# A change to a kernel

A Trainium2 kernel in Tile. Each change is traced through the code before it is run; then its result is given, and at the end why.

## The inputs

From the reference program:

~~~python
D_MODEL = 2048
BATCH = 1
SEQ = 512
DEPTH = 1
N_META = 16
SB_HEADS = 8
SB_HEAD_DIM = D_MODEL // 16
SB_WIDTH = SB_HEADS * SB_HEAD_DIM
POOL_WINDOWS = (2, 4, 8, 16)
POOL_GROUPS = len(POOL_WINDOWS)
POOL_WIDTH = D_MODEL // 2
POOL_GROUP_DIM = POOL_WIDTH // POOL_GROUPS
Q_BLOCK = 128
RMS_EPS = 1e-6
IN_SIZES = (SB_WIDTH, SB_WIDTH, SB_WIDTH, SB_WIDTH, POOL_WIDTH, POOL_WIDTH, D_MODEL, D_MODEL)
IN_COLS = sum(IN_SIZES)
DEPTH_2 = 2
MIX_WIDTH = D_MODEL
EPS = 1e-6
BLOCK = 128
NEG = -1e30
SWA_WIDTH = MIX_WIDTH // 2
SWA_HEAD_DIM = 64
SWA_Q_HEADS = SWA_WIDTH // SWA_HEAD_DIM
SWA_KV_HEADS = 2
SWA_GROUP = SWA_Q_HEADS // SWA_KV_HEADS
WINDOW = 128
MLA_WIDTH = MIX_WIDTH - SWA_WIDTH
MLA_V_DIM = 128
MLA_HEADS = MLA_WIDTH // MLA_V_DIM
MLA_NOPE_DIM = 128
MLA_ROPE_DIM = 64
MLA_QK_DIM = MLA_NOPE_DIM + MLA_ROPE_DIM
Q_LORA_RANK = 384
KV_LORA_RANK = 256
ROPE_THETA = 10000.0
A_Q = SWA_Q_HEADS * SWA_HEAD_DIM
A_KV = SWA_KV_HEADS * SWA_HEAD_DIM
A_GATE = SWA_WIDTH
def setup_inputs(seed=0):
    out = dict(first_inputs(seed))
    for name, value in second_inputs(seed + 1).items():
        if name != "x":
            out[name + "_2"] = value
    return out
def setup_inputs(seed=0):
    import zlib
    import numpy as np
    out = dict(_drawn_inputs(seed))
    spreads = {}
    factors = {'meta_tokens': 2.995,
     'norm_gain': 5.166,
     'attn_norm_g_2': 7.321,
     'swa_sinks_2': 29.784,
     'q_a_norm_g_2': 8.0,
     'kv_a_norm_g_2': 8.0,
     'final_norm_g_2': 8.096}
    for name, (base, spread) in spreads.items():
        noise = np.random.default_rng([zlib.crc32(name.encode()), seed]).standard_normal(out[name].shape)
        drawn = base * np.exp(spread * noise) if base else spread * noise
        out[name] = __import__('jax').numpy.asarray(drawn.astype(out[name].dtype))
    for name, factor in factors.items():
        out[name] = (out[name] * factor).astype(out[name].dtype)
    return out
~~~

## The kernel

This version passes the check below. Parts that the changes do not touch are left out, as marked.

~~~python
import numpy as np
import concourse.bass as bass
import concourse.tile as tile
from concourse import mybir
F32 = mybir.dt.float32
F32R = mybir.dt.float32r
AF = mybir.ActivationFunctionType
ALU = mybir.AluOpType
AX = mybir.AxisListType
PSUM = bass.MemoryType.PSUM
DRAM = bass.MemoryType.DRAM
P = 128
D = 2048
KT = D // P
S = 512
META = 16
NT = S + META
EPS = 1e-6
UW = NT
CH = 1024
STAGE_BUFS = 3
H_BUFS = 3
L_BUFS = 3
AHEAD = 2
U_BUFS = 74
SIDE_BANKS = 5
STEP = 2500
C_ID, C_TRI, C_MASK, C_D, C_COS, C_SIN, C_END = 0, 128, 256, 384, 1152, 1664, 2176
V_NG, V_FG, V_G0, V_G1, V_FG2, V_PS, V_QA, V_KV, V_SK, V_END = 0, 16, 32, 48, 64, 80, 88, 94, 98, 130
ZC0 = [0, 112, 240, 368, 496]
ZW = [512, 400, 272, 144, 16]
ZN = [128, 128, 128, 128, 16]
def mmcost(n):
    return max(108.0, 216.0 * n / 512)
class Unit:
    def __init__(self, chunks, body):
        self.chunks = chunks
        self.body = body
class K:
    def __init__(self, nc, tc, ins, out):
        self.nc, self.tc, self.i, self.out = nc, tc, ins, out
        self.clock = 0.0
        self.gens = []
        self.side_live = 0
        self.hold = None
        self.held = []
    def U(self, name, dt=F32):
        return self.up.tile([P, UW], dt, tag="u", name=name)
    def UR(self, name):
        return self.U(name, F32R)
    def small(self, name):
        return self.smp.tile([P, 4], F32, tag="sm", name=name)
    def bank(self, name):
        return self.pp.tile([P, 512], F32, tag="b", name=name)
    def side_bank(self, name):
        self.side_live += 1
        return self.bank(name)
    def done(self, n=1):
        self.side_live -= n
    def start(self, gen, ready=0.0):
        g = [gen, self.clock + ready, 0, False]
        self.gens.append(g)
        return g
    def advance(self, g):
        try:
            cost, delay, need = next(g[0])
            self.clock += cost
            g[1] = self.clock + delay
            g[2] = need
        except StopIteration:
            g[3] = True
            self.gens.remove(g)
    def poll(self):
        for g in list(self.gens):
            if g[1] <= self.clock and self.side_live + g[2] <= SIDE_BANKS:
                self.advance(g)
        if self.held and self.hold[3]:
            self.release()
    def need(self, *gs):
        for g in gs:
            while not g[3]:
                if self.side_live + g[2] > SIDE_BANKS:
                    others = [x for x in self.gens if x is not g]
                    self.advance(others[0])
                else:
                    self.advance(g)
    def run(self, plan):
        self.chunks = [c for u in plan if isinstance(u, Unit) for c in u.chunks]
        self.ci = self.si = self.di = 0
        self.staged, self.split_w = {}, {}
        for u in plan:
            if isinstance(u, Unit):
                for cost in u.body():
                    self.clock += cost
                    self.poll()
            else:
                u()
    def fetch(self, n):
        while self.di < min(n, len(self.chunks), self.si + STAGE_BUFS):
            ap = self.chunks[self.di]
            half = isinstance(ap, tuple)
            ap = ap[0] if half else ap
            w = ap.shape[-1]
            t = self.wp.tile([P, CH], F32, tag="ws", bufs=STAGE_BUFS, name="ws")
            cuts = [0, 256, w] if self.di == 0 else [0, w]
            for a, b in zip(cuts, cuts[1:]):
                self.nc.sync.dma_start(t[:, a:b], ap[:, a:b])
            self.staged[self.di] = (t, w, half)
            self.di += 1
    def ahead(self, n):
        n = min(n, len(self.chunks))
        while self.si < n:
            self.fetch(self.si + 1)
            t, w, half = self.staged.pop(self.si)
            h = self.wp.tile([P, CH], F32R, tag="wh", bufs=H_BUFS, name="wh")
            if half:
                h3 = h.rearrange("p (k c) -> p k c", c=P)
                t3 = t[:, :w].rearrange("p (k c) -> p k c", c=64)
                self.nc.scalar.copy(h3[:, :, :64], t3)
                self.nc.vector.tensor_tensor(h3[:, :, 64:], t3, h3[:, :, :64].bitcast(F32), ALU.subtract)
                self.split_w[self.si] = (h, None)
                self.si += 1
                continue
            l = self.wp.tile([P, CH], F32R, tag="wl", bufs=L_BUFS, name="wl")
            cuts = [0, 256, w] if self.si == 0 else [0, w]
            for a, b in zip(cuts, cuts[1:]):
                self.nc.scalar.copy(h[:, a:b], t[:, a:b])
                self.nc.vector.tensor_tensor(l[:, a:b], t[:, a:b], h[:, a:b].bitcast(F32), ALU.subtract)
                if self.si == 0 and a == 0:
                    self.first()
            self.split_w[self.si] = (h, l)
            self.si += 1
    def chunk(self):
        self.ahead(self.ci + 1 + AHEAD)
        self.fetch(len(self.chunks))
        w = self.split_w.pop(self.ci)
        self.ci += 1
        return w
    def mm3(self, out, a, b, start, stop, skip=False):
        (ah, al), (bh, bl) = a, b
        mm = self.nc.tensor.matmul
        mm(out, ah, bh, start=start, stop=False, skip_group_check=skip)
        mm(out, ah, bl, start=False, stop=False, skip_group_check=skip)
        mm(out, al, bh, start=False, stop=stop, skip_group_check=skip)
    def low(self, l, src, h, eng=None):
        (eng or self.nc.vector).tensor_tensor(l, src, h.bitcast(F32), ALU.subtract)
    def split(self, h, l, src, eng=None):
        self.nc.scalar.copy(h, src)
        self.low(l, src, h, eng)
    def gemm(self, chunk, kts, rhs, outs, first, last, off=0, m=P, stride=None):
        st = stride or m
        wh, wl = chunk
        for n, kt in enumerate(kts):
            sl = slice(off + n * st, off + n * st + m)
            xh, xl = rhs[kt]
            a, z = first and n == 0, last and n == len(kts) - 1
            mm = self.nc.tensor.matmul
            for w, x, s, e in ((wh, xh, a, False), (wh, xl, False, False), (wl, xh, False, z)):
                for ps, lo, hi in outs:
                    mm(ps, w[:, sl], x[:, lo:hi], start=s, stop=e)
            if n % 2 == 1 or n == len(kts) - 1:
                yield (2 if n % 2 else 1) * 3 * sum(mmcost(hi - lo) for _, lo, hi in outs)
    def evacuate(self, f, b):
        if self.hold is not None and not self.hold[3]:
            self.held.append((f, b))
            if sum(len(x) if isinstance(x, list) else 1 for _, x in self.held) >= 6:
                self.release()
        else:
            f(b)
    def release(self):
        self.need(self.hold)
        self.hold = None
        for f, b in self.held:
            f(b)
        self.held.clear()
    def unit(self, src, rhs, evac, ntok=S, lo=0, kts=None, pre=None):
        nk = src.shape[-1] // P
        kts = kts or list(range(nk))
        chunks = [src[:, c:min(c + CH, nk * P)] for c in range(0, nk * P, CH)]
        def body():
            if pre:
                pre()
            if ntok <= 512:
                b = self.bank("pm")
                outs = [(b[:, :ntok], lo, lo + ntok)]
            else:
                h = ntok // 2
                b = [self.bank("pm"), self.bank("pm2")]
                outs = [(b[0][:, :h], lo, lo + h), (b[1][:, :h], lo + h, lo + ntok)]
            for c in range(len(chunks)):
                w = self.chunk()
                yield from self.gemm(w, kts[c * 8:c * 8 + 8], rhs, outs, c == 0, c == len(chunks) - 1)
            self.evacuate(evac, b)
        return Unit(chunks, body)
    def pair_unit(self, srcs, rhs, evacs, lo=0):
        chunks = [s[:, c * CH:c * CH + CH] for c in range(2) for s in srcs]
        def body():
            bs = [self.bank("pm") for _ in srcs]
            for c in range(2):
                for n, b in enumerate(bs):
                    w = self.chunk()
                    yield from self.gemm(w, list(range(c * 8, c * 8 + 8)), rhs, [(b[:, :S], lo, lo + S)], c == 0, c == 1)
                    if c == 1:
                        self.evacuate(evacs[n], b)
        return Unit(chunks, body)
    def rsqrt(self, ms, out, n, cost=0):
        nc = self.nc
        y = self.U("rsy")
        t = self.U("rst")
        nc.scalar.activation(y[:, :n], ms[:, :n], AF.Ln)
        nc.scalar.activation(y[:, :n], y[:, :n], AF.Exp, scale=-0.5)
        yield cost, 2500, 0
        nc.vector.tensor_tensor(t[:, :n], y[:, :n], y[:, :n], ALU.mult)
        nc.vector.scalar_tensor_tensor(t[:, :n], t[:, :n], -0.5, ms[:, :n], ALU.mult, ALU.mult)
        nc.vector.scalar_tensor_tensor(out[:, :n], t[:, :n], 1.5, y[:, :n], ALU.add, ALU.mult)
    def colsum(self, accs, n, name, ones=None):
        accs = accs if isinstance(accs, list) else [accs]
        pcs = [(0, n)] if n <= 512 else [(0, n // 2), (n // 2, n)]
        r = []
        for a, b in pcs:
            ps = self.side_bank(name)
            for x, acc in enumerate(accs):
                self.nc.tensor.matmul(ps[:, :b - a], self.ones if ones is None else ones, acc[:, a:b], start=x == 0, stop=x == len(accs) - 1)
            r.append((ps, a, b))
        return r
    def rms_gen(self, acc, n, nfeat, out, delay=8000, fast=False):
        ones = None
        if not fast:
            yield 0, delay, 0
            acc, ones = self.halves(acc, n), self.trir[:, P:]
            delay = 2500
        yield 0, delay, 2
        ms = self.U("ms")
        for ps, a, b in self.colsum(acc, n, "pms", ones):
            sc = 1.0 / nfeat if fast else -1.0 / nfeat
            self.nc.vector.tensor_scalar(ms[:, a:b], ps[:, :b - a], sc, EPS, ALU.mult, ALU.add)
            self.done()
        yield from self.rsqrt(ms, out, n, (4 if fast else 2) * mmcost(n))
    def halves(self, acc, n):
        h, l = self.UR("ach"), self.UR("acl")
        self.split(h[:, :n], l[:, :n], acc[:, :n])
        return [h, l]
    def addto(self, acc, src, n, first):
        if first:
            self.nc.gpsimd.tensor_copy(acc[:, :n], src[:, :n])
        else:
            self.nc.gpsimd.tensor_tensor(acc[:, :n], acc[:, :n], src[:, :n], ALU.add)
    def sigmoid_of(self, p, n=S):
        nc = self.nc
        e = self.U("sg")
        nc.vector.tensor_scalar(e[:, :n], p, -80.0, None, ALU.max)
        nc.scalar.activation(e[:, :n], e[:, :n], AF.Exp, scale=-1.0)
        nc.scalar.activation(e[:, :n], e[:, :n], AF.Ln, bias=1.0)
        nc.scalar.activation(e[:, :n], e[:, :n], AF.Exp, scale=-1.0)
        return e
    def build(self):
        nc, tc, i = self.nc, self.tc, self.i
        with tc.tile_pool(name="cst", bufs=1) as cp, tc.tile_pool(name="wp", bufs=1, reuse_waits="tile") as self.wp, \
                tc.tile_pool(name="up", bufs=U_BUFS, reuse_waits="tile") as self.up, \
                tc.tile_pool(name="smp", bufs=16, reuse_waits="tile") as self.smp, \
                tc.tile_pool(name="pp", bufs=8, space=PSUM, reuse_waits="tile") as self.pp, \
                tc.tile_pool(name="dp", bufs=1, space=DRAM) as self.dp, tc.manual_schedule():
            nc.scalar.preload_act_table_set("natural_log_exp_and_others")
            self.vec = cp.tile([P, V_END], F32, name="vec")
            self.cst = cp.tile([P, C_END], F32, name="cst")
# ... lines 266 to 269 left out
            self.ones = cp.tile([P, P], F32, name="ones")
            nc.vector.memset(self.ones, 1.0)
            self.trir = cp.tile([P, 2 * P], F32R, name="trir")
            self.rsb = cp.tile([P, NT], F32, name="rsb")
            self.rsq = cp.tile([P, S], F32, name="rsq")
            self.rs1 = cp.tile([P, S], F32, name="rs1")
            self.v4 = [cp.tile([16, 2, P], F32R, name=f"v4_{n}") for n in range(2)]
            self.xs = [self.dp.tile([KT, P, S], F32, name=f"xs{n}") for n in range(2)]
# ... lines 278 to 281 left out
            self.run(plan)
    def vcol(self, base, n):
        return self.vec[:, base + n:base + n + 1]
    def block1(self, plan):
# ... lines 286 to 288 left out
        def load():
            acc = [self.U("acc0"), self.U("acc1")]
            xts = []
            for kt in range(KT):
                if kt in (1, 8, 12):
                    self.fetch((1, 8, 12).index(kt) + 1)
# ... lines 295 to 299 left out
            def scale_x():
                kt = len(self.X)
                xt = xts[kt]
                h, l = self.UR("xh"), self.UR("xl")
                g = self.vcol(V_NG, kt)
                nc.scalar.activation(h, xt, AF.Copy, scale=g)
                nc.vector.scalar_tensor_tensor(l, xt, g, h.bitcast(F32), ALU.mult, ALU.subtract)
                self.X.append((h, l))
            self.first = scale_x
            for n in range(3):
                self.ahead(n + 1)
                while len(self.X) < (8, 12, KT)[n]:
                    scale_x()
            def sums():
                nc.sync.dma_start(self.cst, i["cst"])
                for kt in range(KT):
                    sq = self.U("sq")
                    nc.scalar.activation(sq, xts[kt], AF.Square)
                    a, e = acc[kt % 2], (nc.gpsimd, nc.vector)[kt % 2]
                    if kt < 2:
                        e.tensor_copy(a, sq)
                    else:
                        e.tensor_tensor(a, a, sq, ALU.add)
                    if kt % 2:
                        yield 0, 1000, 0
                nc.scalar.copy(self.trir[:, :P], self.cst[:, C_TRI:C_TRI + P])
                nc.vector.tensor_scalar(self.trir[:, P:], self.ones, -1.0, None, ALU.mult)
                yield from self.rms_gen(acc, NT, D, self.rsb, 5000, True)
                nc.vector.tensor_scalar(self.rsq, self.rsb[:, META:], P ** -0.5, None, ALU.mult)
            self.hold = self.start(sums(), 15000)
        X = self.X
        hd = [dict() for _ in range(8)]
        self.oa = []
        def wt(n):
            return i["w_in"][n]
        def ev_gate(d, key):
            def f(b):
                p, gs = self.U("p"), self.U("gs")
                nc.vector.tensor_tensor(p[:, :S], b, self.rsb[:, META:], ALU.mult)
                e = self.sigmoid_of(p[:, :S])
                nc.gpsimd.tensor_tensor(gs[:, :S], p[:, :S], e[:, :S], ALU.mult)
                d[key] = gs
            return f
        def ev_q(d):
            def f(b):
                q, h, l = self.U("q"), self.UR("qh"), self.UR("ql")
                nc.vector.tensor_tensor(q[:, :S], b, self.rsq, ALU.mult)
                self.split(h[:, :S], l[:, :S], q[:, :S])
                d["q"] = (h, l)
            return f
        def full(b, name):
            t = self.U(name)
            h = NT // 2
            for n in range(2):
                nc.vector.tensor_tensor(t[:, n * h:n * h + h], b[n][:, :h], self.rsb[:, n * h:n * h + h], ALU.mult)
            return t
        def ev_k(d):
            def f(b):
                t, h, l = full(b, "k"), self.UR("kh"), self.UR("kl")
                self.split(h, l, t, nc.gpsimd)
                d["k"] = (h, l)
                self.start(self.stick(d))
            return f
        def ev_v(d):
            def f(b):
                d["v"] = full(b, "v")
            return f
        plan.append(load)
        for h in range(8):
            d = hd[h]
            d["n"] = h
            if h:
                plan.append(self.unit(wt(24 + h), X, ev_gate(d, "gs"), lo=META))
                plan.append(self.unit(wt(h), X, ev_q(d), lo=META))
            else:
                plan.append(self.pair_unit([wt(24), wt(0)], X, [ev_gate(d, "gs"), ev_q(d)], lo=META))
            plan.append(self.unit(wt(16 + h), X, ev_v(d), ntok=NT))
            plan.append(self.unit(wt(8 + h), X, ev_k(d), ntok=NT))
        merged = [None] * KT
        sm = {}
        def ev_m(n):
            def f(b):
                p = self.U("p")
                nc.vector.tensor_tensor(p[:, :S], b, self.rsb[:, META:], ALU.mult)
                sm[n] = self.sigmoid_of(p[:, :S])
            return f
        def ev_ya(n):
            def f(b):
                merged[n] = self.U("mg")
                nc.vector.tensor_tensor(merged[n][:, :S], b, sm.pop(n)[:, :S], ALU.mult)
            return f
        LAG = 4
        drain = lambda: self.need(*list(self.gens))
        for n in range(KT + LAG):
            if n < KT:
                plan.append(self.unit(wt(48 + n), X, ev_m(n), lo=META))
            if n == LAG - 1:
                plan.append(drain)
            if n >= LAG - 1 and n - LAG + 1 < KT:
                plan.append(self.unit(i["w_au"][n - LAG + 1], self.oa, ev_ya(n - LAG + 1)))
        self.op = []
        us, gps, ug = {}, {}, {}
        def ev_u(t):
            def f(b):
                u = full(b, "uf")
                g = t // 2
                w = 2 << g
                cur, k = u, 1
                while k < w:
                    nx = self.U("win")
                    lo = META - w + 2 * k
                    nc.gpsimd.tensor_tensor(nx[:, lo:], cur[:, lo:], cur[:, lo - k:NT - k], ALU.add)
                    cur, k = nx, 2 * k
                def rest():
                    yield 0, 1300 * (g + 1) + 500, 0
                    pl = self.U("pl")
                    nc.vector.scalar_tensor_tensor(pl[:, :S], cur[:, META:], 1.0 / w, u[:, META:], ALU.mult, ALU.subtract)
                    h, l = self.UR("plh"), self.UR("pll")
                    self.split(h[:, :S], l[:, :S], pl[:, :S])
                    us[t] = (h, l)
                ug[t] = self.start(rest())
            return f
        def mix(g):
            chunks = [i["w_pl"][g]]
            def body():
                w = self.chunk()
                self.need(ug.pop(2 * g), ug.pop(2 * g + 1))
                rhs = [us.pop(2 * g), us.pop(2 * g + 1)]
                for e in range(2):
                    b = self.bank("pm")
                    yield from self.gemm(w, [0, 1], rhs, [(b, 0, S)], True, True, off=e * P, stride=2 * P)
                    t = 2 * g + e
                    o, h, l = self.U("opf"), self.UR("oph"), self.UR("opl")
                    nc.vector.scalar_tensor_tensor(o[:, :S], b, self.vcol(V_PS, t), gps.pop(t)[:, :S], ALU.mult, ALU.mult)
                    self.split(h[:, :S], l[:, :S], o[:, :S])
                    self.op.append((h, l))
# ... lines 436 to 444 left out
        plan.append(self.unit(wt(64), X, ev_m(0), lo=META))
        plan.append(mix(3))
        ms = []
        def fold(n):
            t = merged[n]
            h, l = self.UR("mh"), self.UR("ml")
            self.split(h[:, :S], l[:, :S], t[:, :S], nc.gpsimd if n % 2 else None)
            ms.append((h, l))
            merged[n] = None
        def ev_yp(n):
            def f(b):
                t = self.U("yp")
                nc.vector.tensor_tensor(t[:, :S], b, sm.pop(n)[:, :S], ALU.mult)
                nc.gpsimd.tensor_tensor(merged[n][:, :S], merged[n][:, :S], t[:, :S], ALU.add)
                if n >= KT - 2:
                    self.need(st["fold"])
                    fold(n)
            return f
# ... lines 463 to 466 left out
        def start_fold():
            X.clear()
            def folds():
                for n in range(KT - 2):
                    fold(n)
                    yield 0, 600, 0
            st["fold"] = self.start(folds())
# ... lines 474 to 476 left out
        acc = {}
        def ev_out(n):
            def f(b):
                if n == 0:
                    self.op.clear()
                    acc[0], acc[1] = self.U("acc1"), self.U("acc2")
                xr, hs, fg = xres.pop(n), self.U("hs"), self.U("fgx")
                nc.vector.tensor_tensor(hs[:, :S], b, xr[:, :S], ALU.add)
                nc.scalar.activation(fg[:, :S], hs[:, :S], AF.Copy, scale=self.vcol(V_FG, n))
                nc.sync.dma_start(self.xs[0][n], fg[:, :S])
                h, l = self.UR("xh"), self.UR("xl")
                g = self.vcol(V_G0, n)
                nc.scalar.activation(h[:, :S], fg[:, :S], AF.Copy, scale=g)
                nc.vector.scalar_tensor_tensor(l[:, :S], fg[:, :S], g, h[:, :S].bitcast(F32), ALU.mult, ALU.subtract)
                for a, t in ((0, hs), (1, fg)):
                    sq = self.U("sq")
                    nc.scalar.activation(sq[:, :S], t[:, :S], AF.Square)
                    self.addto(acc[a], sq, S, n == 0)
                self.X.append((h, l))
            return f
        xres = {}
        def pre_x(n):
            def f():
                xres[n] = self.U("xr")
                nc.sync.dma_start(xres[n][:, :S], i["xT"][n][:, META:])
            return f
        for n in range(KT):
            plan.append(self.unit(i["w_out"][n], ms, ev_out(n), pre=pre_x(n)))
        def rms2():
            ms.clear()
            self.norm = self.hold = self.start(self.rms_both(acc))
        plan.append(rms2)
    def rms_both(self, acc):
        nc = self.nc
        yield 0, 6000, 0
# ... lines 512 to 528 left out
    def stick(self, d):
# ... lines 530 to 547 left out
        rest = [self.UR("sph"), self.UR("spl")], [self.UR("ah"), self.UR("al")], [self.UR("ch"), self.UR("cl")]
        off = {2: 0, 3: 272, 4: 416}
        def place(which, b):
            if b >= 2:
                return [t[:ZN[b], off[b]:off[b] + ZW[b]] for t in rest[which]]
            return [t[:, :ZW[b]] for t in (self.UR("sh"), self.UR("sl"))]
        def mask(t, b):
            dw = min(112 if b == 0 else P, ZW[b])
            base = META if b == 0 else 0
            nc.gpsimd.affine_select(t[:ZN[b], :dw], t[:ZN[b], :dw], [[1, dw]], ALU.is_gt, 0.0, base=base, channel_multiplier=-1)
        def scores(b):
            nb, w, c0 = ZN[b], ZW[b], ZC0[b]
            z[b] = self.side_bank("z")
            o = z[b][:nb, :w]
            ks, qs = slice(b * P, b * P + nb), slice(c0, S)
            self.mm3(o, (k[0][:, ks], k[1][:, ks]), (q[0][:, qs], q[1][:, qs]), True, True, True)
            a = spa[b] = self.U("spa")[:nb, :w]
            nc.scalar.activation(a, o, AF.Abs)
            nc.scalar.activation(a, a, AF.Exp, scale=-1.0)
            nc.scalar.activation(a, a, AF.Ln, bias=1.0)
            return 3 * mmcost(w)
        def soft(b):
            nb, w = ZN[b], ZW[b]
            s = spf[b] = spa.pop(b)
            nc.vector.scalar_tensor_tensor(s, z[b][:nb, :w], 0.0, s, ALU.max, ALU.add)
            mask(s, b)
            return 0
        def halves(b):
            s = spf[b]
            sp[b] = place(0, b)
            self.split(sp[b][0], sp[b][1], s, nc.gpsimd if b < 2 else None)
            if b == 4:
                cum[4] = sp[4]
            elif b:
                n2 = ZN[b + 1]
                nc.gpsimd.tensor_tensor(s[:n2, P:], s[:n2, P:], spf.pop(b + 1), ALU.add)
            return 0
        def later(b):
            cum[b] = place(2, b)
            self.split(cum[b][0], cum[b][1], spf[b])
            return 0
        def weights(b):
# ... lines 590 to 595 left out
            for t, b2, lhs in parts:
                lo = ZC0[b2] - ZC0[b]
                for x in range(2):
                    mm(o[:nb, lo:lo + ZW[b2]], lhs, t[x], start=False, stop=b2 == b and x == 1, skip_group_check=True)
                    c += mmcost(ZW[b2])
            a = af[b] = self.U("af")[:nb, :w]
# ... lines 602 to 607 left out
        def probs(b):
            am[b] = place(1, b)
            self.split(am[b][0], am[b][1], af.pop(b))
            return 0
        W, Z = weights, scores
        for ops, need in (
            (((Z, 4), (Z, 3)), 1),
            (((soft, 4), (soft, 3), (Z, 2)), 1),
# ... lines 616 to 624 left out
        ):
            c = 0
            for f, b in ops:
                c += f(b)
            yield c, STEP, need
        k = q = None
        yield 0, 1500, 1
        spf.clear()
        rest[0].clear()
        rest[2].clear()
        o = self.side_bank("o")
        c = 0
        for n, (x, y) in enumerate(((0, 0), (0, 1), (1, 0))):
            for b in range(5):
                vv = v4[:, x] if b == 4 else (vh, vl)[x][:, b * P:b * P + P]
                mm(o[:, ZC0[b]:S], vv, am[b][y], start=n == 0 and b == 0, stop=n == 2 and b == 4, skip_group_check=True)
                c += mmcost(ZW[b])
        t, h, l = self.U("of"), self.UR("oh"), self.UR("ol")
        nc.vector.tensor_tensor(t[:, :S], o, d.pop("gs")[:, :S], ALU.mult)
        self.done()
        yield c, 1500, 0
        self.split(h[:, :S], l[:, :S], t[:, :S])
        self.oa.append((h, l))
    def layer(self, plan, l):
        nc, i = self.nc, self.i
        X = self.X
        w2 = i["w_in_2"][l]
        st = {}
        def rs_ready():
            if self.norm is not None:
                self.need(self.norm)
                self.norm = None
                nc.vector.tensor_scalar(self.rsq, self.rsb[:, :S], 64 ** -0.5, None, ALU.mult)
        def scaled(b, name, rs=None):
            rs_ready()
            t = self.U(name)
            nc.vector.tensor_tensor(t[:, :S], b, (self.rsb if rs is None else rs)[:, :S], ALU.mult)
            return t
        def ev_ka(b):
            t = scaled(b, "kf")
            st["K"] = []
            for kv in range(2):
                hh, ll = self.UR("khh"), self.UR("kll")
                src = t[64 * kv:64 * kv + 64, :S]
                own, oth = slice(64 * kv, 64 * kv + 64), slice(64 - 64 * kv, 128 - 64 * kv)
                nc.scalar.copy(hh[own, :S], src)
                nc.scalar.copy(hh[oth, :S], src)
                self.low(ll[own, :S], src, hh[own, :S])
                self.low(ll[oth, :S], src, hh[own, :S])
                st["K"].append((hh, ll))
        def ev_va(b):
            st["gv"] = self.start(va_gen(scaled(b, "vf")))
# ... lines 677 to 692 left out
        def stack(t):
            sa, sb = self.UR("sa"), self.UR("sb")
            nc.scalar.copy(sa[:64, :S], t[:64, :S])
            nc.scalar.copy(sb[64:, :S], t[64:, :S])
            self.low(sa[64:, :S], t[:64, :S], sa[:64, :S])
            self.low(sb[:64, :S], t[64:, :S], sb[64:, :S])
            return sa, sb
        qs = {}
        self.ya = ya = []
        def ev_qa(n):
            def f(b):
                qs[n] = stack(scaled(b, "qf", self.rsq))
            return f
        def gate(b):
            p, gs = scaled(b, "p"), self.U("gs")
            e = self.sigmoid_of(p[:, :S])
            nc.gpsimd.tensor_tensor(gs[:, :S], p[:, :S], e[:, :S], ALU.mult)
            return gs
        def ev_ga(n):
            def f(b):
                self.need(st["gv"])
                self.swa_last = self.start(self.swa(l, n, qs.pop(n), gate(b), st["K"][n // 4], st["V"][n // 4], ya), 3000)
            return f
        plan.append(self.pair_unit([w2[8], w2[9]], X, [ev_ka, ev_va]))
        for n in range(8):
            plan.append(self.unit(w2[n], X, ev_qa(n)))
            plan.append(self.unit(w2[10 + n], X, ev_ga(n)))
        cf = {"q": [], "k": []}
        cn = {"q": [], "k": []}
        accs = {}
        def ev_c(key, n, last):
            def f(b):
                t = scaled(b, "cf")
                if n == 0:
                    accs[key] = self.U("cacc")
                sq = self.U("sq")
                nc.scalar.activation(sq[:, :S], t[:, :S], AF.Square)
                self.addto(accs[key], sq, S, n == 0)
                cf[key].append(t)
                if last:
                    st["g" + key] = self.start(norm_c(key))
            return f
        def norm_c(key):
            rc = self.U("rc")
            nf = len(cf[key])
            yield from self.rms_gen(accs.pop(key), S, nf * P, rc, 4000)
            if key == "q":
                nc.vector.tensor_scalar(rc[:, :S], rc[:, :S], 192 ** -0.5, None, ALU.mult)
            base = V_QA + 3 * l if key == "q" else V_KV + 2 * l
            for n in range(nf):
                t = cf[key][n]
                h, lo = self.UR("cnh"), self.UR("cnl")
                nc.vector.scalar_tensor_tensor(t[:, :S], t[:, :S], self.vcol(base, n), rc[:, :S], ALU.mult, ALU.mult)
                self.split(h[:, :S], lo[:, :S], t[:, :S])
                cn[key].append((h, lo))
            cf[key].clear()
            yield 0, 0, 0
        def rope(x, n, use):
            t1, t2 = self.U("rp1"), self.U("rp2")
            yield 0, 800, 0
            nc.gpsimd.tensor_tensor(t1[:n, :S], x[:n, :S], self.cos[:n], ALU.mult)
            for a in range(0, n, 32):
                o = a + 32 if a % 64 == 0 else a - 32
                nc.vector.tensor_tensor(t2[o:o + 32, :S], x[a:a + 32, :S], self.sin[a:a + 32], ALU.mult)
            yield 0, 2500, 0
            nc.gpsimd.tensor_tensor(t1[:n, :S], t1[:n, :S], t2[:n, :S], ALU.add)
            yield 0, 1500, 0
            use(t1)
        def kr_unit():
            src = i["w_kr"][l]
            chunks = [(src[:, :512],), (src[:, 512:],)]
            def body():
                b = self.bank("pm")
                for c in range(2):
                    w = self.chunk()[0]
                    for n in range(8):
                        for p in range(2):
                            mm = nc.tensor.matmul
                            mm(b, w[:, n * P:n * P + P], X[8 * c + n][p][:, :S], start=c + n + p == 0, stop=c + n + p == 9)
                        yield 2 * mmcost(S)
                rs_ready()
                x, t = self.U("krf"), self.U("krt")
                nc.scalar.copy(t[:64, :S], b[64:])
                nc.vector.tensor_tensor(x[:64, :S], b[:64], t[:64, :S], ALU.add)
                nc.vector.tensor_tensor(x[:64, :S], x[:64, :S], self.rsb[:64, :S], ALU.mult)
                def use(r):
                    h, lo = self.UR("krh"), self.UR("krl")
                    nc.scalar.copy(h[:64, :S], r[:64, :S])
                    nc.scalar.copy(h[64:, :S], r[:64, :S])
                    self.low(lo[:64, :S], r[:64, :S], h[:64, :S])
                    self.low(lo[64:, :S], r[:64, :S], h[:64, :S])
                    st["KR"] = (h, lo)
                st["gr"] = self.start(rope(x, 64, use))
            return Unit(chunks, body)
        for n in range(3):
            plan.append(self.unit(w2[18 + n], X, ev_c("q", n, n == 2)))
        for n in range(2):
            plan.append(self.unit(w2[21 + n], X, ev_c("k", n, n == 1)))
        plan.append(kr_unit())
        gb = {}
        def ev_gb(n):
            def f(b):
                gb[n] = gate(b)
            return f
        for n in range(8):
            plan.append(self.unit(w2[23 + n], X, ev_gb(n)))
        self.yb = yb = {}
        pr = {}
        def head(h):
            hh, ll = self.UR("mh"), self.UR("ml")
            def f(b):
                nc.scalar.copy(hh[:, :S], b)
                self.low(ll[:, :S], b, hh[:, :S])
            return (hh, ll), f
        def proj(n):
            w = i["w_mla"][l, n]
            chunks = [w[:, 0:768], w[:, 768:1536], w[:, 1536:2176]]
            def body():
                if n == 0:
                    self.need(st["gq"], st["gk"], st["gr"])
                cq, ck = cn["q"], cn["k"]
                d = {}
                pr[n] = d
                c = self.chunk()
                b = self.bank("pm")
                yield from self.gemm(c, [0, 1, 2], cq, [(b, 0, S)], True, True)
                x = self.U("qrf")
                nc.scalar.copy(x[:, :S], b)
                def use(r):
                    d["qr"] = stack(r)
                d["gr"] = self.start(rope(x, P, use))
                b = self.bank("pm")
                d["qn0"], f = head(0)
                yield from self.gemm(c, [0, 1, 2], cq, [(b, 0, S)], True, True, off=384)
                f(b)
                c = self.chunk()
                b = self.bank("pm")
                d["kn0"], f = head(0)
                yield from self.gemm(c, [0, 1], ck, [(b, 0, S)], True, True, off=512)
                f(b)
                vs = []
                for half in range(2):
                    b = self.bank("pm")
                    for t in range(2):
                        ts = slice((2 * half + t) * P, (2 * half + t) * P + P)
                        for kt in range(2):
                            ws = slice(kt * 256, kt * 256 + 256)
                            self.mm3(b[:, t * 256:t * 256 + 256], (ck[kt][0][:, ts], ck[kt][1][:, ts]),
                                     (c[0][:, ws], c[1][:, ws]), kt == 0, kt == 1)
                        yield 6 * 109
                    pv, f = head(0)
                    f(b)
                    vs.append(pv)
                d["v"] = vs
                self.start(self.mla(l, 2 * n, d, st["KR"], gb.pop(2 * n), yb), 8000)
                c = self.chunk()
                b = self.bank("pm")
                d["qn1"], f = head(1)
                yield from self.gemm(c, [0, 1, 2], cq, [(b, 0, S)], True, True)
                f(b)
                b = self.bank("pm")
                d["kn1"], f = head(1)
                yield from self.gemm(c, [0, 1], ck, [(b, 0, S)], True, True, off=384)
                f(b)
                self.start(self.mla(l, 2 * n + 1, d, st["KR"], gb.pop(2 * n + 1), yb), 8000)
                if n == 3:
                    cn["q"].clear()
                    cn["k"].clear()
            return Unit(chunks, body)
        part = {}
        def ev_wa(n):
            def f(b):
                xr = xres.pop(n)
                part[n] = self.U("part")
                nc.vector.tensor_tensor(part[n][:, :S], b, xr[:, :S], ALU.add)
            return f
        xres = {}
        def pre_x(n):
            def f():
                for j in ([0, 1] if n == 0 else [n + 1] if n + 1 < KT else []):
                    xr = xres[j] = self.U("xr")
                    nc.sync.dma_start(xr[:, :S], self.xs[l][j])
                    if l == 0:
                        nc.gpsimd.tensor_tensor(xr[:, :S], xr[:, :S], self.rs1, ALU.mult)
            return f
        def clear_x():
            self.need(self.swa_last)
            X.clear()
            st.pop("K")
            st.pop("V")
        plan.append(clear_x)
        wo = i["w_out_2"][l]
        at = {0: [0], 3: [1], 7: [2], 10: [3]}
        for n in range(KT):
            for p in at.get(n, []):
                plan.append(proj(p))
            plan.append(self.unit(wo[n][:, :CH], ya, ev_wa(n), pre=pre_x(n)))
        ybl = []
        def drain():
            ya.clear()
            self.need(*list(self.gens))
            ybl.extend(yb[n] for n in range(8))
            yb.clear()
        plan.append(drain)
        acc = {}
        def ev_wb(n):
            def f(b):
                if n == 0:
                    acc[0] = self.U("xacc")
                x = self.U("x1")
                nc.vector.tensor_tensor(x[:, :S], b, part.pop(n)[:, :S], ALU.add)
                sq = self.U("sq")
                nc.scalar.activation(sq[:, :S], x[:, :S], AF.Square)
                self.addto(acc[0], sq, S, n == 0)
                nc.sync.dma_start(self.xs[1][n], x[:, :S])
                h, lo = self.UR("xh"), self.UR("xl")
                g = self.vcol(V_G1, n)
                nc.scalar.activation(h[:, :S], x[:, :S], AF.Copy, scale=g)
                nc.vector.scalar_tensor_tensor(lo[:, :S], x[:, :S], g, h[:, :S].bitcast(F32), ALU.mult, ALU.subtract)
                X.append((h, lo))
            return f
        if l == 0:
            for n in range(KT):
                plan.append(self.unit(wo[n][:, CH:], ybl, ev_wb(n)))
            def end():
                ybl.clear()
                self.norm = self.hold = self.start(self.rms_gen(acc.pop(0), S, D, self.rsb))
            plan.append(end)
            return
        H = S // 2
        xg = {}
        def ev_last(n, t):
            def f(b):
                if n == 0:
                    acc[t] = [self.U("xacc")]
                x, sq = self.U("x2"), self.U("sq")
                if n % 2 == 0:
                    xg[n // 2, t] = self.U("xg")
                nc.vector.tensor_tensor(x[:, :H], b[:, :H], part[n][:, t * H:t * H + H], ALU.add)
                def rest():
                    yield 0, 1200, 0
                    nc.scalar.activation(sq[:, :H], x[:, :H], AF.Square)
                    if n < KT - 1:
                        self.addto(acc[t][0], sq, H, n == 0)
                    else:
                        acc[t].append(sq)
                    nc.scalar.activation(xg[n // 2, t][:, n % 2 * H:n % 2 * H + H], x[:, :H], AF.Copy, scale=self.vcol(V_FG2, n))
                g = self.start(rest())
                if n == KT - 1:
                    self.need(g)
                    g = self.start(finish(t))
                    if t:
                        self.need(g)
            return f
        def store(t, n, x):
            dst = self.out[2 * n:2 * n + 2].rearrange("a p c -> p a c")[:, :, t * H:t * H + H]
            (nc.sync, nc.scalar)[n % 2].dma_start(dst, x[:, :S].rearrange("p (a c) -> p a c", a=2))
        def finish(t):
            rs = self.U("rsl")
            late = []
            yield from self.rms_gen(acc.pop(t), H, D, rs, 5000, True)
            for n in range(KT // 2):
                x = xg.pop((n, t))
                x3 = x[:, :S].rearrange("p (a c) -> p a c", a=2)
                eng = nc.gpsimd if n % 3 == 1 else nc.vector
                eng.tensor_tensor(x3, x3, rs[:, :H].unsqueeze(1).to_broadcast([P, 2, H]), ALU.mult)
                late.append((n, x))
                if len(late) > 1 or t:
                    store(t, *late.pop(0))
                yield 0, 2600, 0
            for x in late:
                store(t, *x)
        for t in range(2):
            for n in range(KT):
                plan.append(self.unit(wo[n][:, CH:], ybl, ev_last(n, t), ntok=H, lo=t * H))
    def swa(self, l, n, S2, gs, kk, vv, ya):
        nc = self.nc
        mm = nc.tensor.matmul
        ps, pr = {}, {}
        D0 = self.cst[:, C_D:C_D + 512]
        D1 = self.cst[:, C_D + 256:C_D + 768]
        for a in range(2):
            yield 0, 0, 2
            hd = 2 * n + a
            slope = 2.0 ** (-8.0 * (hd + 1) / 16)
            s = [self.side_bank("s0"), self.side_bank("s1")]
            for qb in range(4):
                k0 = max(0, P * (qb - 1))
                o = s[qb // 2][:, (qb % 2) * 256:(qb % 2) * 256 + 256]
                q = S2[a][:, qb * P:qb * P + P]
                mm(o, q, kk[0][:, k0:k0 + 256], start=True, stop=False)
                mm(o, q, kk[1][:, k0:k0 + 256], start=False, stop=True)
            pb = [self.U("p0"), self.U("p1")]
            m, sm, es = self.small("m"), self.small("sm"), self.small("es")
            sink = self.vcol(V_SK, 16 * l + hd)
            for c in range(2):
                nc.vector.scalar_tensor_tensor(pb[c][:, :S], (D0, D1)[c], -slope, s[c], ALU.mult, ALU.add)
                nc.vector.tensor_reduce(m[:, 2 * c:2 * c + 2], pb[c][:, :S].rearrange("p (a b) -> p a b", a=2), AX.X, ALU.max)
            nc.vector.tensor_scalar(m, m, sink, -1.0, ALU.max, ALU.mult)
            self.done(2)
            yield 8 * 109, 3000, 0
            for qb in range(4):
                t = pb[qb // 2][:, (qb % 2) * 256:(qb % 2) * 256 + 256]
                nc.scalar.activation(t, t, AF.Exp, bias=m[:, qb:qb + 1], accum_out=sm[:, qb:qb + 1])
            nc.scalar.activation(es, m, AF.Exp, bias=sink)
            yield 0, 2000, 0
            nc.vector.tensor_tensor(sm, sm, es, ALU.add)
            nc.vector.reciprocal(sm, sm)
            for qb in range(4):
                t = pb[qb // 2][:, (qb % 2) * 256:(qb % 2) * 256 + 256]
                nc.gpsimd.tensor_scalar(t, t, sm[:, qb:qb + 1], 1.0, ALU.mult, ALU.mult)
            pr[a] = pb
        S2 = None
        yield 0, 3000, 2
        pt = {}
        for a in range(2):
            t = [self.side_bank("t0"), self.side_bank("t1")]
            pb = pr.pop(a)
            def tr(kb, qb):
                half = 0 if qb == kb + 1 or kb == 0 and qb == 0 else 1
                c = (kb % 2) * 256 + (qb - kb) * P
                s = (qb % 2) * 256 + half * P
                nc.tensor.transpose(t[kb // 2][:, c:c + P], pb[qb // 2][:, s:s + P], self.ident)
            pt[a] = []
# ... lines 1017 to 1028 left out
        y, h, lo = self.U("yf"), self.UR("yh"), self.UR("yl")
        t = self.U("yt")
        os = [self.side_bank("o0"), self.side_bank("o1")]
        for a in range(2):
            o = os[a]
            for x, (kb, q) in enumerate((kb, q) for kb in range(4) for q in range(2)):
                w = 256 if kb < 3 else P
                c = (kb % 2) * 256
                mm(o[:, kb * P:kb * P + w], vv[:, kb * P:kb * P + P], pt[a][kb // 2][q][:, c:c + w],
                   start=x == 0, stop=x == 7, skip_group_check=True)
            r, r2 = slice(64 * a, 64 * a + 64), slice(64 - 64 * a, 128 - 64 * a)
            nc.scalar.copy(t[r, :S], o[r2])
            nc.vector.tensor_tensor(y[r, :S], o[r], t[r, :S], ALU.add)
        nc.gpsimd.tensor_tensor(y[:, :S], y[:, :S], gs[:, :S], ALU.mult)
        self.done(2)
        yield 16 * 109, 4000, 0
        self.split(h[:, :S], lo[:, :S], y[:, :S], nc.gpsimd)
        ya.append((h, lo))
    def mla(self, l, hd, d, kr, gs, yb):
# ... lines 1048 to 1051 left out
        yield 0, 0, 3
        self.need(d["gr"])
        qn, kn, qr = d[f"qn{a}"], d[f"kn{a}"], d["qr"][a]
        s = [self.side_bank("s") for _ in range(3)]
# ... lines 1056 to 1067 left out
        for qb in (3, 2, 0, 1):
# ... lines 1069 to 1071 left out
            dg = o[:, w - P:]
            nc.vector.tensor_tensor(dg, dg, self.maskneg, ALU.add)
            nc.vector.tensor_reduce(ms[:, qb:qb + 1], o, AX.X, ALU.max, negate=True)
        yield c, 3000, 0
        for qb in (3, 2, 0, 1):
# ... lines 1077 to 1088 left out
        for qb in (3, 2, 0, 1):
            bk, c0 = place[qb]
            t = pb[bk][:, c0:c0 + (qb + 1) * P]
            nc.gpsimd.tensor_scalar(t, t, sm[:, qb:qb + 1], 1.0, ALU.mult, ALU.mult)
        yield 0, 5000, 3
        where = {0: (0, 0), 1: (1, 0), 3: (1, 384), 2: (2, 0)}
# ... lines 1095 to 1112 left out
        for x in range(3):
            v, p = ((0, 0), (0, 1), (1, 0))[x]
            for kb in range(4):
# ... lines 1116 to 1119 left out
                mm(o[:, kb * P:], vt[:, vc:vc + P], pt[n][p][:, c0:c0 + w],
                   start=x == 0 and kb == 0, stop=x == 2 and kb == 3, skip_group_check=True)
                c += mmcost(w)
        y, h, lo = self.U("yf"), self.UR("yh"), self.UR("yl")
        nc.vector.tensor_tensor(y[:, :S], o, gs[:, :S], ALU.mult)
        self.done()
        yield c, 1500, 0
        self.split(h[:, :S], lo[:, :S], y[:, :S], nc.gpsimd)
        yb[hd] = (h, lo)
def layouts(v):
    c = np.ascontiguousarray
    f = np.float32
    def coltiles(w, n):
        k = w.shape[0] // P
        return c(w[:, :n * P].reshape(k, P, n, P).transpose(2, 1, 0, 3).reshape(n, P, k * P))
    def cols(g):
        return g.reshape(-1, P).T
    a = {}
    hs = np.concatenate([v["meta_tokens"], v["x"][0]], axis=0)
    a["xT"] = c(hs.T.reshape(KT, P, NT))
    a["w_in"] = coltiles(v["w_in"][0], 80)
    a["w_au"] = coltiles(v["w_attn_up"][0], 16)
# ... lines 1142 to 1146 left out
    a["w_in_2"] = np.stack([coltiles(full[l], 31) for l in range(2)])
    a["w_kr"] = c(w2[:, :, 2944:3008].reshape(2, KT, P, 64).transpose(0, 2, 1, 3).reshape(2, P, KT * 64))
    a["w_out_2"] = np.stack([coltiles(v["w_out_2"][l], 16) for l in range(2)])
    qb = v["w_q_b_2"].reshape(2, 3, P, 8, 192)
# ... lines 1151 to 1180 left out
    k[:, C_COS:C_COS + S] = np.tile(cs, (4, 1))
# ... lines 1182 to 1184 left out
def kernel(**inputs):
    import concourse.bacc as bacc
    from concourse.bass_utils import run_bass_kernel_spmd
    arrays = layouts({n: np.asarray(t) for n, t in inputs.items()})
    nc = bacc.Bacc("TRN2", target_bir_lowering=False, num_devices=1)
    ins = {n: nc.dram_tensor(n, t.shape, mybir.dt.from_np(t.dtype), kind="ExternalInput").ap() for n, t in arrays.items()}
    out = nc.dram_tensor("out", (KT, P, S), F32, kind="ExternalOutput").ap()
    with tile.TileContext(nc) as tc:
        K(nc, tc, ins, out).build()
    res = run_bass_kernel_spmd(nc, [arrays], core_ids=[0])
    o = res.results[0]["out"].reshape(D, S)
    return np.ascontiguousarray(o.T).reshape(1, S, D)
~~~

## The check

Each version is built for the chip and then run in the instruction-level simulator with its race detector on. The run must end, and the outputs must be finite and agree with the reference within bounds. A version can fail by a data race, a semaphore race, a deadlock, NaN or inf, wrong values, a read of memory that it has not written, or a refusal by the build. The simulator fills memory that was never written with NaN and refuses most reads of bytes that still belong to an earlier tile. Tile gives a tile its slot at its first write; tiles of one tag take their slots in the order in which the code first writes them, while other ready work may be reordered; a deadlock over slots is found when the kernel is built.

## Change 1, to the kernel above

~~~diff
--- before.py
+++ after.py
@@ -19,10 +19,10 @@
 UW = NT
 CH = 1024
 STAGE_BUFS = 3
-H_BUFS = 3
-L_BUFS = 3
-AHEAD = 2
-U_BUFS = 74
+H_BUFS = 4
+L_BUFS = 4
+AHEAD = 3
+U_BUFS = 70
 SIDE_BANKS = 5
 STEP = 2500
 C_ID, C_TRI, C_MASK, C_D, C_COS, C_SIN, C_END = 0, 128, 256, 384, 1152, 1664, 2176
@@ -920,37 +920,42 @@
             plan.append(end)
             return
         H = S // 2
-        xg = {}
-        def ev_last(n, t):
+        NL = H_BUFS
+        xg, kept = {}, {}
+        def ev_last(n, lo, hi):
             def f(b):
                 if n == 0:
-                    acc[t] = [self.U("xacc")]
+                    acc[0] = self.U("xacc")
+                w = hi - lo
                 x, sq = self.U("x2"), self.U("sq")
-                if n % 2 == 0:
-                    xg[n // 2, t] = self.U("xg")
-                nc.vector.tensor_tensor(x[:, :H], b[:, :H], part[n][:, t * H:t * H + H], ALU.add)
+                nc.vector.tensor_tensor(x[:, :w], b[:, :w], part[n][:, lo:hi], ALU.add)
                 def rest():
                     yield 0, 1200, 0
-                    nc.scalar.activation(sq[:, :H], x[:, :H], AF.Square)
-                    if n < KT - 1:
-                        self.addto(acc[t][0], sq, H, n == 0)
-                    else:
-                        acc[t].append(sq)
-                    nc.scalar.activation(xg[n // 2, t][:, n % 2 * H:n % 2 * H + H], x[:, :H], AF.Copy, scale=self.vcol(V_FG2, n))
+                    nc.scalar.activation(sq[:, :w], x[:, :w], AF.Square)
+                    if n == 0:
+                        nc.gpsimd.tensor_copy(acc[0][:, lo:hi], sq[:, :w])
+                    elif n < KT - 1:
+                        nc.gpsimd.tensor_tensor(acc[0][:, lo:hi], acc[0][:, lo:hi], sq[:, :w], ALU.add)
+                    for t in range(lo // H, hi // H):
+                        key = n // 2, t
+                        if key not in xg:
+                            xg[key] = self.U("xg")
+                        c = t * H - lo
+                        nc.scalar.activation(xg[key][:, n % 2 * H:n % 2 * H + H], x[:, c:c + H], AF.Copy, scale=self.vcol(V_FG2, n))
                 g = self.start(rest())
                 if n == KT - 1:
                     self.need(g)
-                    g = self.start(finish(t))
-                    if t:
+                    g = self.start(finish(lo // H, [acc[0][:, lo:hi], sq]))
+                    if hi == S:
                         self.need(g)
             return f
         def store(t, n, x):
             dst = self.out[2 * n:2 * n + 2].rearrange("a p c -> p a c")[:, :, t * H:t * H + H]
             (nc.sync, nc.scalar)[n % 2].dma_start(dst, x[:, :S].rearrange("p (a c) -> p a c", a=2))
-        def finish(t):
+        def finish(t, accs):
             rs = self.U("rsl")
             late = []
-            yield from self.rms_gen(acc.pop(t), H, D, rs, 5000, True)
+            yield from self.rms_gen(accs, H, D, rs, 0 if t else 2000, True)
             for n in range(KT // 2):
                 x = xg.pop((n, t))
                 x3 = x[:, :S].rearrange("p (a c) -> p a c", a=2)
@@ -959,12 +964,22 @@
                 late.append((n, x))
                 if len(late) > 1 or t:
                     store(t, *late.pop(0))
-                yield 0, 2600, 0
+                yield 0, 600, 0
             for x in late:
                 store(t, *x)
+        def half(n, t):
+            def body():
+                if not t:
+                    kept[n] = self.chunk()
+                b = self.bank("pm")
+                yield from self.gemm(kept[n], range(8), ybl, [(b[:, :H], t * H, t * H + H)], True, True)
+                ev_last(n, t * H, t * H + H)(b)
+            return Unit([] if t else [wo[n][:, CH:]], body)
+        for n in range(KT - NL):
+            plan.append(self.unit(wo[n][:, CH:], ybl, ev_last(n, 0, S)))
         for t in range(2):
-            for n in range(KT):
-                plan.append(self.unit(wo[n][:, CH:], ybl, ev_last(n, t), ntok=H, lo=t * H))
+            for n in range(KT - NL, KT):
+                plan.append(half(n, t))
     def swa(self, l, n, S2, gs, kk, vv, ya):
         nc = self.nc
         mm = nc.tensor.matmul
~~~

### Trace

1. The hunks in order.
 - Constants: `H_BUFS`, `L_BUFS` 3 to 4, `AHEAD` 2 to 3 (tags `wh`, `wl`), `U_BUFS` 74 to 70 (tag `u`).
 - `ev_last(n, lo, hi)`: one shared `acc[0]`, widths of 512 or 256, and `xg` tiles made inside `rest()`.
 - `finish(t, accs)`: the sums are passed in; the delay falls from 5000 to 2000 (t=0) or 0 (t=1).
 - The step in `finish` falls from 2600 to 600.
 - `half(n, t)` and `kept`: the last 4 chunks stay split and are used for both token halves. The plan is now 12 full units, 4 halves at t=0 and 4 at t=1.

2. Space. A `u` tile holds 528*4 = 2112 bytes, so four fewer give back 8448. One more `wh` and one more `wl` of 4096 each take 8192. The sum falls by 256 bytes per partition, which closes the space question.

3. Can `wh`/`wl` run out? `chunk()` at `ci` calls `ahead(ci + 4)`, so ci..ci+3 are split: 4 tiles for 4 slots. The new one, ci+3, takes the slot of ci-1, whose matmuls have already been emitted. At `half(12, 0)` the last four chunks are 12..15; `n = min(n, len(self.chunks))` caps the split, and nothing asks for a fifth. `half(12..15, 1)` has an empty chunk list and reads `kept[n]`. Every kept tile still owns its slot. Closed.

4. Is 70 enough for `u`? Sample peaks, taking lifetimes up to the last access:
 - `ev_ya`: X 32, oa 16, merged plus sm 16, one new: 65.
 - `ev_gb(6)`: X 32, ya 16, gb 6, cn 10, KR 2, then p, e, gs: 69.
 - `ev_out(14)`: ms 32, X 28, acc 2, hs, fg, h, l, sq: 67, since `xr` is dead after its add.
 - Final phase: part 16, ybl 16, xg at most 16, and a few temporaries: well under.
 
 The temporaries of `stick`, `swa` and `mla` are partly left out, so their exact peaks cannot be formed. The printed lines show no overrun.

5. Indices of `ev_last`. Full unit: lo=0, hi=512, w=512, t in {0,1}, c = 0 and 256, so `x[:, c:c + H]` is in range. Half t=1: lo=256, hi=512, w=256, t=1, c=0. The bank is read at `b[:, :w]` and the matmuls wrote `b[:, :H]`, the same 256 columns. `xg` (6,0) is made at n=12 and its second half is filled at n=13. At n=0 the copy writes `acc[0][:, 0:512]`; n=1..11 add at full width, n=12..14 by halves. n=15 is passed as `sq`, and `colsum` sums the two in one bank with start on the first. Each value is written before it is read, so the arithmetic closes.

6. Does n=14's add precede the sum? Its `rest()` starts at T. The next half unit polls at T+648 (runs to the 1200 yield, due T+1848), T+1296 and T+1944 (finishes). `ev_last(15)` comes after T+2592. Closed.

7. Does `finish(0)` end? Generators advance only in `poll()` and `need()`. Nothing calls `need` on it: the code has `if hi == S: self.need(g)`, and for t=0 hi is 256. It must therefore complete through the polls of the four t=1 halves.
 A half yields at kt 1, 3, 5, 7, each `2*3*mmcost(256)` = 648. Four halves give 16 polls. With T0 the start of `finish(0)`:
 - Poll 1, 648: runs to `yield 0, delay, 2`, due 2648.
 - Polls 2 to 4 (last 2592): not due.
 - Poll 5, 3240: `colsum` and the first part of `rsqrt`; the yield costs 4*108 = 432, so the clock becomes 3672, due 6172.
 - Polls 6, 7, 8 (4320, 4968, 5616): not due.
 - Poll 9, 6264: n=0, due 6864.
 - Poll 10, 6912: n=1, due 7512.
 - Poll 11, 7560: n=2. Poll 12, 8208: n=3. Poll 13, 8856: n=4.
 - Poll 14, 9504: n=5, due 10104. Poll 15, 10152: n=6, due 10752.
 - Poll 16, 10800: n=7, then `yield 0, 600, 0`, due 11400.
 
 No poll is left, and the generator stands at its last yield.

8. What remains undone at that yield? For t=0, `if len(late) > 1 or t` holds one item back: n=1 stores 0, and so on until n=7 stores 6. Item 7 waits for `for x in late: store(t, *x)`, which needs a 17th advance.

9. Can another call give that advance? After poll 16, `ev_last(15, 256, 512)` runs. `need(g)` on `rest` advances only `rest`. Then `need(g)` on `finish(1)` advances others only if `self.side_live + g[2] > SIDE_BANKS`. The side banks are all given back by then, so 0 + 2 > 5 is false. `need` does not poll. The body ends, the plan ends, and `self.run(plan)` is the last line of `build`. The t=1 `rest` generators yield cost 0, so they do not stretch the clock. The old code had 64 polls over 41 us for t=1 against roughly 30 us of `finish(0)`, so it had slack.
 Lines 278 to 281 of `build` are left out. The two printed plan builders append no drain after the t=1 halves, and four lines are about what creating the plan and calling `block1` and `layer` twice takes.

10. The consequence. `store(0, 7, x)` would write `out[14:16]` for tokens 0..255. No other line writes those bytes: `store(1, 7, x)` covers tokens 256..511. The output tensor keeps 2*128*256 elements never written, which the simulator holds as NaN. This is not a deadlock, since no instruction waits for the missing DMA, and no on-chip read meets unwritten bytes.

11. Other places. `store` uses sync and scalar queues with an SBUF source whose leading dim is the partitions, unchanged. `finish(1)` is driven to its end and stores at once because `or t` holds. PSUM: the halves take one bank each from 8, and `pms` one side bank. Nothing here comes first.

12. Weighing. The missing last store of the first token half follows from the build-time clock and is the same on every schedule. A shortage of `u` slots is only possible, in partly hidden generators. The forecast is a build and run that end, with non-finite values in the output for features 1792..2047 at tokens 0..255.

Verdict before the run: it produces NaN or inf (chance of passing: 8 in 100).

### Result

The version produced NaN or inf.

~~~text
output 0 (1, 512, 2048): relative error nan (under 2e-2 is asked for); farthest at (0, 0, 1792): nan for -4.311671733856201; 65536 of 1048576 elements are not finite
~~~

## Trying a fix

Steps 7 to 10 found it: `(0, 0, 1792)` begins the tile pair of `store(0, 7, x)`, and the 65536 non-finite elements are its 2*128*256. `ev_last` must drive every live generator to its end, `finish(0)` included, whatever the number of polls.

~~~diff
--- before.py
+++ after.py
@@ -948,5 +948,5 @@
                     g = self.start(finish(lo // H, [acc[0][:, lo:hi], sq]))
                     if hi == S:
-                        self.need(g)
+                        self.need(*list(self.gens))
             return f
         def store(t, n, x):
~~~

At the last `ev_last` the list holds `finish(0)` and `finish(1)` in that order. The first needs one advance, which emits `store(0, 7, x)`; the second then runs to its end as before. No tile is added, and the stored `xg` tile is complete. All other 983040 elements were finite, though the message does not show whether they agree with the reference. That remains the main risk. Chance of passing: 93 in 100.

The patched version passed the check.

The pass confirms the forecast for this build and run; the patched version was not run on a chip. The patch cures the fault, since `finish(0)` now ends whatever the poll count. It gives up nothing of the change, though the store of item 7 of the first half is still emitted only after the matmuls of the last half unit. The same drain at the end of `run` would also cover any other generator left suspended there.

## Why change 1 failed

The rule comes from the code: a generator moves only when `poll()` or `need()` advances it, and one left suspended emits nothing further. The kernel before the change was protected by 64 polls, about 41 us; its `finish(0)` ended at the 53rd, about 35 us, since each delay is rounded up to a poll.

A chip is harmed too (not run): the failing program contains no DMA for those bytes, so they keep whatever the output buffer held.

The trace in hindsight. Steps 7 to 10 decided it, and the forecast's cause is the real one. Recounting confirms the 16 polls and the times 3240, 3672, 6172, 6264 and 10800.

Step 8 is false in one count: "which needs a 17th advance". `finish(0)` is advanced at polls 1, 5 and 9 to 16, ten times, so the missing one is its 11th advance, at what would be a 17th poll. The finding stands. Step 9's "roughly 30 us" for the old `finish(0)` is close to the sum of its delays and its one cost of 432, 28.7 us. Counted in polls 648 apart, a 2600 step takes five polls, so the old slack was smaller than the trace says but was there.

Step 9 left the hidden lines of `build` as a small doubt, and the failing result settles that nothing there drains. Step 4 could not form the `u` peaks in the partly hidden generators. The patched version passed with 70 slots, which settles that doubt for it as well. No second fault appeared behind the first.

To carry over. When a change shortens the work that polls background generators, or adds to their yields or delays, count the remaining polls against every yield and delay of each generator that nothing drains. Check especially what is emitted after its last yield, such as a held-back store.
